# A change to a kernel

A Trainium2 kernel in Tile. Each change is traced through the code before it is run; then its result is given, and at the end why.

## The inputs

From the reference program:

~~~python
D_MODEL = 1024
BATCH = 1
SEQ = 512
DEPTH = 2
GRID_W = 64
CTX_LEN = 256
N_EVEN = (DEPTH + 1) // 2
N_ODD = DEPTH // 2
MIX_W = D_MODEL
EPS = 1e-6
DA_HEADS = 4
DA_V_DIM = (MIX_W // 2) // DA_HEADS
DA_QK_DIM = DA_V_DIM // 2
DA_QK_W = DA_HEADS * 2 * DA_QK_DIM
DA_V_W = DA_HEADS * DA_V_DIM
Q_BLOCK = 128
ROPE_THETA = 10000.0
POOL_WINDOWS = (2, 4, 8, 16)
POOL_W = MIX_W // 2
POOL_GDIM = POOL_W // len(POOL_WINDOWS)
EV_IN_W = 2 * DA_QK_W + DA_V_W + POOL_W
HG_HEAD_DIM = 128
HG_HEADS = MIX_W // HG_HEAD_DIM
HG_CHUNK = 64
HG_IN_W = 5 * MIX_W
D_FF = 2816
CONV_W = 3
kernel_name = "hybrid_diffattn_pool_hgrn2_dit_block"
_drawn_inputs = setup_inputs
def setup_inputs(seed: int = 0) -> dict:
    key = jax.random.key(seed)
    ks = jax.random.split(key, 26)
    f32 = jnp.float32
    def nrm(k, shape, scale):
        return jax.random.normal(k, shape, f32) * scale
    D = D_MODEL
    return {
        "x": nrm(ks[0], (BATCH, SEQ, D), 1.0),
        "c": nrm(ks[1], (BATCH, D), 1.0),
        "ctx": nrm(ks[2], (BATCH, CTX_LEN, D), 1.0),
        "c_ctx": nrm(ks[3], (D,), 1.0),
        "w_mod": nrm(ks[4], (DEPTH, D, 6 * D), 0.5 * D ** -0.5),
        "b_mod": nrm(ks[5], (DEPTH, 6 * D), 0.02),
        "ev_w_in": nrm(ks[6], (N_EVEN, D, EV_IN_W), D ** -0.5),
        "ev_w_out": nrm(ks[7], (N_EVEN, DA_V_W + POOL_W, D), (DA_V_W + POOL_W) ** -0.5),
        "da_lq1": nrm(ks[8], (N_EVEN, DA_QK_DIM), 0.1),
        "da_lk1": nrm(ks[9], (N_EVEN, DA_QK_DIM), 0.1),
        "da_lq2": nrm(ks[10], (N_EVEN, DA_QK_DIM), 0.1),
        "da_lk2": nrm(ks[11], (N_EVEN, DA_QK_DIM), 0.1),
        "da_subln": 1.0 + nrm(ks[12], (N_EVEN, DA_V_W), 0.02),
        "pool_w": nrm(ks[13], (N_EVEN, len(POOL_WINDOWS), POOL_GDIM, POOL_GDIM), POOL_GDIM ** -0.5),
        "pool_scale": 1.0 + nrm(ks[14], (N_EVEN, POOL_W), 0.02),
        "hg_w_in": nrm(ks[15], (N_ODD, D, HG_IN_W), D ** -0.5),
        "hg_w_out": nrm(ks[16], (N_ODD, MIX_W, D), MIX_W ** -0.5),
        "hg_lb_logits": nrm(ks[17], (2, DEPTH, MIX_W), 0.5),
        "hg_norm": 1.0 + nrm(ks[18], (N_ODD, MIX_W), 0.02),
        "ffn_w_up": nrm(ks[19], (DEPTH, D, 2 * D_FF), D ** -0.5),
        "ffn_conv_w": nrm(ks[20], (DEPTH, CONV_W, 2 * D_FF), CONV_W ** -0.5),
        "ffn_conv_b": nrm(ks[21], (DEPTH, 2 * D_FF), 0.02),
        "ffn_w_down": nrm(ks[22], (DEPTH, D_FF, D), D_FF ** -0.5),
        "final_norm": 1.0 + nrm(ks[23], (D,), 0.02),
    }
def setup_inputs(seed=0):
    import zlib
    import numpy as np
    out = dict(_drawn_inputs(seed))
    spreads = {}
    factors = {'da_lq1': 5.851,
     'da_lk1': 64.0,
     'da_lq2': 64.0,
     'da_subln': 28.25,
     'pool_scale': 89.039,
     'hg_lb_logits': 7.671,
     'hg_norm': 151.909,
     'ffn_conv_b': 41.233,
     'final_norm': 25.593,
     'da_lk2': 8.0,
     'ctx': 4.205}
    for name, (base, spread) in spreads.items():
        noise = np.random.default_rng([zlib.crc32(name.encode()), seed]).standard_normal(out[name].shape)
        drawn = base * np.exp(spread * noise) if base else spread * noise
        out[name] = __import__('jax').numpy.asarray(drawn.astype(out[name].dtype))
    for name, factor in factors.items():
        out[name] = (out[name] * factor).astype(out[name].dtype)
    return out
~~~

## The kernel

This version passes the check below. Parts that the changes do not touch are left out, as marked.

~~~python
import math
from contextlib import ExitStack
import numpy as np
import concourse.bass as bass
import concourse.tile as tile
from concourse import mybir
from concourse.masks import make_identity
from concourse._compat import with_exitstack
F32 = mybir.dt.float32
F32R = mybir.dt.float32r
U32 = mybir.dt.uint32
I32 = mybir.dt.int32
# ... lines 13 to 15 left out
PSUM = bass.MemoryType.PSUM
P = 128
D = 1024
KT = D // P
NL = 512
NC = 256
NT = NL + NC
NU = NT + 24
# ... lines 24 to 31 left out
SEGS = ((0, NL), (NL, NC))
LAT = SEGS[:1]
HALF = ((0, NC), (NC, NC))
THIRD = HALF + SEGS[1:]
# ... lines 36 to 41 left out
def constants():
# ... lines 43 to 46 left out
    for p in range(P):
        axis, half, j = (p // 32) % 2, (p // 16) % 2, p % 16
# ... lines 49 to 51 left out
        if half == 0:
# ... lines 53 to 55 left out
    for g, w in enumerate(WINDOWS):
# ... lines 57 to 60 left out
    for n, m in enumerate(LEVELS[2:]):
# ... lines 62 to 66 left out
def run(units):
    for _, unit in units:
        unit()
def mix(units, more):
    total, part = sum(cost for cost, _ in units), sum(cost for cost, _ in more)
    out, more, a, b = [], list(more), 0, 0
    for cost, unit in units:
        out.append((cost, unit))
        a += cost
        while more and b * total < a * part:
            b += more[0][0]
            out.append(more.pop(0))
# ... lines 79 to 82 left out
        at = len(out)
# ... lines 84 to 89 left out
def weave(steps, n, units, power=1.0):
    total, done = sum(cost for cost, _ in units), 0
    units = hoist(units)
    for i in range(n):
        next(steps)
# ... lines 95 to 98 left out
class Net:
    def __init__(self, ctx, tc, a, dbg=None):
# ... lines 101 to 104 left out
        self.np = ctx.enter_context(tc.tile_pool(reuse_waits="tile", name="np", bufs=2))
        self.wp = ctx.enter_context(tc.tile_pool(reuse_waits="tile", name="wp", bufs=3))
# ... lines 107 to 110 left out
        self.auxtag = "aux"
        self.mstag = "pm"
        self.acc = {}
    def t(self, pool, shape, tag, dt=F32, **kw):
        self.n += 1
        return pool.tile(shape, dt, tag=tag, name=f"{tag}_{self.n}", **kw)
    def mm(self, out, lhsT, rhs, start, stop):
        return self.nc.tensor.matmul(out, lhsT=lhsT, rhs=rhs, start=start, stop=stop)
    def load_cols(self, src, c0):
        raw = self.t(self.wp, [P, KT, 256], "raw", bufs=2)
        self.nc.sync.dma_start(raw, src[:, c0:c0 + 256].rearrange("(k p) c -> p k c", p=P))
        return raw
    def load_rows(self, src, r0):
        raw = self.t(self.wp, [P, 2, D], "raw", bufs=2)
        self.nc.sync.dma_start(raw, src[r0:r0 + 256, :].rearrange("(k p) c -> p k c", p=P))
        return raw
    def split(self, view, pool=None, shape=None, tag="w", eng=None, tags=None, bufs=(None, None), follow=()):
        pool = pool or self.wp
        shape = shape or [P, KT, P]
        hi, lo = (self.t(pool, shape, x, F32R, bufs=n) for x, n in zip(tags or (tag + "h", tag + "l"), bufs))
        insts = (self.nc.scalar.activation(hi, view, AF.Copy),
                 (eng or self.nc.vector).tensor_tensor(lo, view, hi.bitcast(F32), op=ALU.subtract))
        for inst, prev in zip(insts, follow):
            self.after(inst, prev)
        return hi, lo
    def col_tiles(self, src, c0, raw=None):
        raw = raw or self.load_cols(src, c0)
        return [self.split(raw[:, :, j * P:(j + 1) * P]) for j in range(2)]
    def row_tiles(self, src, r0, **kw):
        raw = self.load_rows(src, r0)
        return [self.split(raw[:, j, :], shape=[P, D], **kw) for j in range(2)]
    def up(self, w, out, seg, ks=range(KT)):
        o, n = seg
        wh, wl = w
        for k in ks:
# ... lines 146 to 154 stand in the diff
        for i, ((wh, wl), (gh, gl)) in enumerate(zip(ws, gs)):
            if len(gh.shape) == 2:
                gh, gl = gh[:, o:o + n], gl[:, o:o + n]
            elif n < NL:
                gh, gl = gh[:, o // NC, :], gl[:, o // NC, :]
            self.mm(out, wh[:, c], gh, i == 0, False)
            self.mm(out, wh[:, c], gl, False, False)
            self.mm(out, wl[:, c], gh, False, i == len(ws) - 1)
    def xres(self, f, seg):
        o, n = seg
        return self.xl[:, f, o:o + n] if o < NL else self.xc[:, f, :]
    def residual(self, f, out, seg, gate):
        o, n = seg
        cond = 0 if o < NL else 1
        x = self.xres(f, seg)
        self.nc.vector.scalar_tensor_tensor(x, in0=out, scalar=gate[:, f, cond:cond + 1], in1=x,
                                            op0=ALU.mult, op1=ALU.add)
    def warm(self, n, prev=None):
# ... lines 173 to 181 stand in the diff
                nc.sync.dma_start(row, self.a["w_mod_t"][0, (2 * b + j) * P:(2 * b + j + 1) * P, :])
            raws = [self.t(pool, [P, 4, 256], "mraw", bufs=4) for _ in range(2)]
            for half in range(2):
# ... lines 185 to 213 stand in the diff
            last = self.mm(pm[:, 256 + 2 * j:258 + 2 * j], m[:, j * P:(j + 1) * P], self.sel, True, True)
        at = (l * 6 + v) * 8 + 2 * b
        nc.vector.scalar_tensor_tensor(
            self.modc[l, v][:, 2 * b:2 * b + 2, :], in0=pm[:, 256:260].rearrange("p (j c) -> p j c", c=2),
            scalar=1.0 if v in (1, 4) else 0.0, in1=self.colA[:, at:at + 2].unsqueeze(2).to_broadcast([P, 2, 2]),
            op0=ALU.add, op1=ALU.add)
        return last
    def mod_units(self, l, vs):
        raws = []
        def load(v, b):
            raws.append(self.load_cols(self.a["w_mod"][l], v * D + b * 256))
        def unit(v, b):
            if b == 0:
                self.modc[l, v] = self.t(self.cp, [P, KT, 2], f"mod{l}{v}")
            raw = raws.pop()
            self.mod_block(l, v, b, (raw[:, 0:4, :], raw[:, 4:8, :]), self.t(self.ps, [P, NL], "mm"))
        return [x for v in vs for b in range(4)
                for x in ((0.1, lambda v=v, b=b: load(v, b)), (0.8, lambda v=v, b=b: unit(v, b)))]
    def row_mod(self, l, v, f, row, conds):
        nc = self.nc
        if f == 0:
            self.modc[l, v] = self.t(self.cp, [P, KT, 2], f"mod{l}{v}")
        m = self.modc[l, v]
        for cond in range(conds):
            junk = self.t(self.np, [P, NL], "sq").bitcast(mybir.dt.bfloat16)
            nc.vector.scalar_tensor_tensor(junk, in0=row, scalar=1.0, in1=self.cb[:, cond, :], op0=ALU.mult, op1=ALU.mult,
                                           accum_out=m[:, f, cond:cond + 1])
        if f == KT - 1:
            bias = self.colA[:, (l * 6 + v) * 8:(l * 6 + v) * 8 + 8]
            for cond in range(conds):
                nc.vector.scalar_tensor_tensor(m[:, :, cond], in0=m[:, :, cond], scalar=1.0 if v in (1, 4) else 0.0,
                                               in1=bias, op0=ALU.add, op1=ALU.add)
    def row_units(self, l, vs):
        raws = []
        def load(v, f):
            raws.append(self.t(self.wp, [P, 2, D], "raw", bufs=2))
            r0 = (v * KT + f) * P
            self.nc.sync.dma_start(raws[-1], self.a["w_mod_t"][l, r0:r0 + 2 * P, :].rearrange("(k p) c -> p k c", p=P))
        def unit(v, f):
            self.row_mod(l, v, f, raws[-1][:, f % 2, :], 2)
        return [x for v in vs for f in range(0, KT, 2)
                for x in ((0.1, lambda v=v, f=f: load(v, f)), (0.1, lambda v=v, f=f: unit(v, f)), (0.1, lambda v=v, f=f: unit(v, f + 1)))]
    def mods(self, items, pool):
        raws, todo = [], [(l, v, f) for l, v in items for f in range(KT)]
        def load(n):
            while todo and len(raws) < n:
                l, v, f = todo.pop(0)
                raws.append((self.t(pool, [P, D], "mraw", bufs=3), l, v, f))
                r0 = (v * KT + f) * P
                self.nc.sync.dma_start(raws[-1][0], self.a["w_mod_t"][l, r0:r0 + P, :])
        load(2)
        yield
        while raws:
            load(3)
            row, l, v, f = raws.pop(0)
            self.row_mod(l, v, f, row, 1 if l == 1 and v > 1 else 2)
# ... lines 270 to 274 left out
    def drain(self):
        for _ in self.bg:
            pass
    def setup(self, sp):
        nc, a, cp = self.nc, self.a, self.cp
        self.ident = self.t(cp, [P, P], "ident")
        make_identity(nc, self.ident)
# ... lines 282 to 287 left out
        self.sel = self.t(self.xcp, [P, 2], "sel")
        nc.vector.tensor_reduce(self.sel, self.ident.rearrange("p (j c) -> p c j", c=32)[:, 0:2, :], axis=AX.X, op=ALU.add)
        self.xl = self.t(cp, [P, KT, NL], "xl")
        self.xc = self.t(self.xcp, [P, KT, NC], "xc")
        self.hh = self.t(cp, [P, KT, NT], "hh", F32R)
        self.hl = self.t(cp, [P, KT, NT], "hl", F32R)
        self.loaded = nc.scalar.preload_act_table_set("natural_log_exp_and_others")
        cc = self.t(sp, [P, 2, KT], "cc", bufs=1)
        nc.sync.dma_start(cc, a["cols"][:, 0:16].rearrange("p (c k) -> p c k", c=2))
        self.cols = self.t(cp, [P, 504], "cols")
        nc.scalar.dma_start(self.cols, a["cols"][:, 16:520])
        self.colA, self.colC = self.cols[:, 0:120], self.cols[:, 120:504]
        self.cs = self.t(self.xcp, [P, KT, 32], "cs")
        nc.vector.memset(self.cs, 0.0)
        e = self.t(sp, [P, 2, KT], "e", bufs=1)
        self.after(nc.scalar.activation(e, cc, AF.Exp, scale=-1.0), self.loaded)
        nc.vector.tensor_scalar(e, e, scalar1=1.0, scalar2=None, op0=ALU.add)
        nc.vector.reciprocal(e, e)
        nc.vector.tensor_tensor(self.cs[:, :, 0:2].rearrange("p k c -> p c k"), cc, e, op=ALU.mult)
        self.gain = self.t(cp, [P, 4], "gain")
        nc.vector.tensor_scalar(self.gain, self.colA[:, 96:100], scalar1=(1.0 - LINIT) * 0.5 ** 0.5, scalar2=None, op0=ALU.mult)
    def conv_col(self, l, tap, ft):
        i = (l * 3 + tap) * 44 + ft if tap < 3 else 264 + l * 44 + ft
        return self.colC[:, i:i + 1]
    def rstd(self, out, ms, scale, eps=None):
        self.after(self.nc.scalar.activation(out, ms, AF.Ln, scale=scale, bias=self.eps if eps is None else eps),
                   self.loaded)
        self.nc.scalar.activation(out, out, AF.Exp, scale=-0.5)
    def modulate(self, f, seg, l, v, r, xn):
        nc = self.nc
        o, n = seg
        cond = 0 if o < NL else 1
        sc = self.modc[l, v + 1][:, f, cond:cond + 1]
        sh = self.modc[l, v][:, f, cond:cond + 1]
        hh, hl = (x[:, f, o:o + n] for x in (self.hh, self.hl))
        first = nc.vector.scalar_tensor_tensor(xn, in0=self.xres(f, seg), scalar=sc, in1=r, op0=ALU.mult, op1=ALU.mult)
        if f == 0 and o == 0:
            self.xn0 = first
        nc.scalar.activation(hh, xn, AF.Identity, bias=sh)
        return nc.vector.scalar_tensor_tensor(hl, in0=xn, scalar=sh, in1=hh.bitcast(F32), op0=ALU.add, op1=ALU.subtract)
    def first_norm(self):
        tc, nc, a = self.tc, self.nc, self.a
        with ExitStack() as s:
            sp = s.enter_context(tc.tile_pool(reuse_waits="tile", name="sp", bufs=2))
            self.setup(sp)
            W, raws = a["ev_w_in"][0], {}
            def load_x(dst, src, f, n):
                nc.sync.dma_start(dst[:, f:f + n, :], src[f * P:(f + n) * P, :].rearrange("(k p) t -> p k t", p=P))
            for i in range(4):
                load_x(self.xl, a["x_t"], 2 * i, 2)
# ... lines 338 to 367 stand in the diff
                raw = raws[b][:, b % 2]
                for a0 in (1, 0):
                    nc.sync.dma_start(raw[:, :, a0, :], W[2 * b * P:2 * (b + 1) * P, 512 * a0:512 * a0 + 256].rearrange("(k p) c -> p k c", p=P))
# ... lines 371 to 406 stand in the diff
        for i, n in enumerate(("da_lq1", "da_lk1", "da_lq2", "da_lk2")):
            nc.sync.dma_start(pr[:, i, :], a[n].to_broadcast([P, 64]))
        pd = self.t(self.np, [P, 8, 64], "tmp")[:, :2, :]
        self.after(nc.vector.tensor_tensor(pd, pr[:, 0::2, :], pr[:, 1::2, :], op=ALU.mult), self.modulated)
        s = self.t(self.np, [P, 2], "sq")
        nc.vector.tensor_reduce(s, pd, axis=AX.X, op=ALU.add)
        e = self.t(self.np, [P, 2], "sq")
        self.after(nc.scalar.activation(e, s, AF.Exp), self.loaded)
        self.lam = self.t(pool, [P, 1], "lam")
        nc.vector.tensor_tensor(self.lam, e[:, 0:1], e[:, 1:2], op=ALU.subtract)
        nc.vector.tensor_scalar(self.lam, self.lam, scalar1=LINIT, scalar2=None, op0=ALU.add)
    def even_mixer(self):
        tc, nc, a = self.tc, self.nc, self.a
        with ExitStack() as s:
            kp = s.enter_context(tc.tile_pool(reuse_waits="tile", name="ev", bufs=1))
            tp = s.enter_context(tc.tile_pool(reuse_waits="tile", name="evt", bufs=2))
            self.kp, self.tmp = kp, tp
            self.mmbufs = 2
            self.c0 = self.t(kp, [P, N_C0], "c0")
            self.pw = self.t(kp, [P, 4, P], "pw")
            self.params_even(kp, tp)
            self.auxtag, self.mstag = "mm", "o"
            self.v = self.t(kp, [P, 6, 512], "v")
            W, Wo = a["ev_w_in"][0], a["ev_w_out"][0]
            q, k = {}, {}
            v0 = self.v_units(W, 0, self.load_cols(W, 1024))
            nc.sync.dma_start(self.c0, a["cst"][:, 0:N_C0])
            nc.sync.dma_start(self.pw, a["pool_w"][0].rearrange("g c d -> c g d"))
            for j in range(2):
                k[j] = self.t(tp, [P, NT], "k", bufs=2)
                nc.scalar.activation(k[j], self.k01[j][:, :NT], AF.Copy)
            for j in range(2):
                q[j] = self.t(tp, [P, NT], "q", bufs=4)
                nc.scalar.activation(q[j][:, :NL], self.q01[j], AF.Copy, scale=SC)
            self.psq_stack.close()
            self.pso = s.enter_context(tc.tile_pool(reuse_waits="tile", name="pso", bufs=2, space=PSUM))
            for j in range(2):
                out = self.t(self.ps, [P, NL], "mm")[:, :NC]
                self.up(self.wq[j], out, SEGS[1])
                nc.scalar.activation(q[j][:, NL:], out, AF.Copy, scale=SC)
            attn = self.attention(q, k)
            rows = self.row_units(0, (3, 4))
            run(mix(v0[:3], rows[:3]))
            for j in range(2):
                self.rope(k[j])
            run(mix(v0[3:5], rows[3:6]))
            self.rope(q[0])
            next(attn)
            run(v0[5:6] + rows[6:9])
            self.rope(q[1])
            run(v0[6:] + rows[9:12])
            ds, raws = {}, []
            pools = [self.pool_units(W, g, raws, ds) for g in range(4)]
# ... lines 460 to 463 left out
            weave(attn, 7, mix(mix(first, mods), rows[12:]))
            second = pools[0][0] + mix(pools[1][0][:3], pools[0][1]) + pools[1][0][3:] + mix(pools[2][0][:3], pools[1][1]) + pools[2][0][3:] + mix(pools[3][0][:3], pools[2][1]) + pools[3][0][3:] + mix(outs[:3], pools[3][1]) + outs[3:]
            quads = self.out_quads(Wo)
            cats = [(0.01, lambda h=h: self.to_cat(h, q[h], (0, NT))) for h in range(2)]
            weave(attn, 17, second + quads[:2] + quads[2:] + cats, 1.1)
            next(attn)
            last = self.out_units(Wo, 0, True)
            run(last[:3])
            next(attn)
            run(last[3:])
            self.todo = self.out_proj(a["ev_w_out"][0], 2, self.modc[0, 2], lambda seg: self.norm(seg, 0, 3), THIRD)
            self.tap("mix0")
    def to_cat(self, kt, y, seg):
        o, n = seg
        self.nc.scalar.activation(self.hh[:, kt, o:o + n], y, AF.Copy)
        self.nc.vector.tensor_tensor(self.hl[:, kt, o:o + n], y, self.hh[:, kt, o:o + n].bitcast(F32),
# ... lines 480 to 483 left out
    def acc_add(self, f, seg):
# ... lines 485 to 487 left out
        if f == 0:
            self.acc[o] = self.t(self.np, [P, 2, NC], "acc")
        acc = self.acc[o][:, i, :]
        x = self.xres(f, seg)
        if f < 2:
            nc.scalar.activation(acc, x, AF.Square)
            return
        sq = self.t(self.np, [P, NC], "sq2")
        nc.scalar.activation(sq, x, AF.Square)
        (nc.gpsimd if f in (3, 4, 5) else nc.vector).tensor_tensor(acc, acc, sq, op=ALU.add)
    def segmented(self, segs, body, then, first=3, rate=1, defer=False):
        todo = iter(())
        for seg in segs:
            for f in range(KT):
                body(f, seg)
                if f >= first:
                    for _ in range(1 if f == first else rate):
                        next(todo, None)
            for _ in todo:
# ... lines 507 to 511 left out
        for _ in todo:
            pass
    def norm(self, seg, l, v):
        o, n = seg
        ms = self.t(self.pso if self.mstag == "o" else self.ps, [P, NL], self.mstag, bufs=self.mmbufs if self.mstag == "mm" else 1)[:, :n]
        for i in range(2):
            self.mm(ms, self.ones, self.acc[o][:, i, :], i == 0, i == 1)
        r = self.acc[o][:, 0, :]
        self.rstd(r, ms, 1.0 / D)
        nc, cond = self.nc, 0 if o < NL else 1
        yield
        for f in range(KT):
            sc = self.modc[l, v + 1][:, f, cond:cond + 1]
            sh = self.modc[l, v][:, f, cond:cond + 1]
            hh, hl = (x[:, f, o:o + n] for x in (self.hh, self.hl))
            x = self.xres(f, seg)
            xn = self.t(self.np, [P, NL], "sq")[:, :n]
            nc.vector.scalar_tensor_tensor(xn, in0=x, scalar=sc, in1=r, op0=ALU.mult, op1=ALU.mult)
            nc.scalar.activation(hh, xn, AF.Identity, bias=sh)
            nc.vector.scalar_tensor_tensor(hl, in0=xn, scalar=sh, in1=hh.bitcast(F32), op0=ALU.add, op1=ALU.subtract)
            yield
    def ffn_pre(self, l):
        nc, Wu = self.nc, self.a["ffn_w_up"][l]
        ra, rg = self.load_cols(Wu, 0), self.load_cols(Wu, DFF)
        ws = []
        self.pre = (ra, rg, ws)
        for raw, j in ((ra, 0), (rg, 0), (ra, 1)):
            eng = nc.gpsimd if l and ws else nc.vector
            ws.append(self.split(raw[:, :, j * P:(j + 1) * P], eng=eng))
            yield
    def odd_pre(self):
        W = self.a["hg_w_in"][0]
        raw = self.load_cols(W, D)
        ws = [self.split(raw[:, 4 * i:4 * i + 4, :], shape=[P, 4, 256]) for i in range(2)]
        raw = self.load_cols(W, 2048)
        self.pre = (ws, raw, self.split(raw[:, :, 0:P]))
    def ffn(self, l, segs):
        tc, nc, a = self.tc, self.nc, self.a
        with ExitStack() as s:
            tp = s.enter_context(tc.tile_pool(reuse_waits="tile", name=f"ff{l}", bufs=2))
            ps = s.enter_context(tc.tile_pool(reuse_waits="tile", name=f"psf{l}", bufs=2, space=PSUM))
            self.tmp, self.ps = tp, ps
# ... lines 554 to 560 left out
            prev = None
            for c in range(FT // 2):
# ... lines 563 to 568 left out
                if prev is not None:
                    self.ffn_down(l, Wd, *prev, segs)
                prev = (c, gs)
            self.loaded = nc.scalar.preload_act_table_set("natural_log_exp_and_others")
            self.after(self.loaded, self.last_silu)
            if l == 0:
                self.todo = self.ffn_down(l, Wd, *prev, THIRD, lambda seg: self.norm(seg, 1, 0), self.odd_pre, True)
                self.drain()
            else:
                self.ffn_last(l, Wd, *prev)
            self.tap(f"ffn{l}")
    def ffn_down(self, l, Wd, c, gs, segs, then=None, pre=None, defer=False):
        ws = self.row_tiles(Wd, c * 256, **({"pool": self.tmp, "tag": "d", "bufs": (4, 4)} if l == 0 and c > 8 else {}))
        if pre:
            pre()
        def body(f, seg):
            out = self.t(self.ps, [P, NL], "mm", bufs=self.mmbufs)[:, :seg[1]]
# ... lines 586 to 591 left out
    def first_gated(self, l, segs):
        nt = segs[-1][0] + segs[-1][1]
        ra, rg, ws = self.pre
        ws = list(zip((0, FT, 1), ws))
        cs = {i: self.t(self.tmp, [P, nt], "cv", bufs=4) for i, _ in ws}
        for seg in segs:
            o, n = seg
            outs = [self.t(self.ps, [P, NL], "mm", bufs=self.mmbufs)[:, :n] for _ in ws]
            for p in range(0, n, NC):
                for (i, w), out in zip(ws, outs):
                    self.up(w, out[:, p:p + NC], (o + p, NC))
                    if l or i == 1:
                        for _ in self.todo:
                            pass
            for (i, _), out in zip(ws, outs):
                self.conv(l, i, cs[i], out, seg)
        gs = [self.gate(cs[0], cs[FT])]
        i, w = FT + 1, self.split(rg[:, :, P:2 * P])
        cs[i] = self.t(self.tmp, [P, nt], "cv", bufs=4)
        for seg in segs:
            out = self.t(self.ps, [P, NL], "mm", bufs=self.mmbufs)[:, :seg[1]]
            self.up(w, out, seg)
            self.conv(l, i, cs[i], out, seg)
        return gs + [self.gate(cs[1], cs[i])]
    def gated(self, l, ft, wa, wg, segs):
        nt = segs[-1][0] + segs[-1][1]
        ws = ((ft, wa), (FT + ft, wg))
        cs = [self.t(self.tmp, [P, nt], "cv", bufs=4) for _ in ws]
        for seg in segs:
            outs = [self.t(self.ps, [P, NL], "mm", bufs=self.mmbufs)[:, :seg[1]] for _ in ws]
            for (_, w), out in zip(ws, outs):
                self.up(w, out, seg)
            for (i, _), c, out in zip(ws, cs, outs):
                self.conv(l, i, c, out, seg)
        return self.gate(*cs)
    def conv(self, l, i, c, out, seg):
        o, n = seg
        self.nc.scalar.activation(c[:, o:o + n], out, AF.Identity, scale=self.conv_col(l, 1, i), bias=self.conv_col(l, 3, i))
        for d, s, tap in ((1, 0, 0), (0, 1, 2)):
            self.nc.vector.scalar_tensor_tensor(
                c[:, o + d:o + n - s], in0=out[:, s:n - d], scalar=self.conv_col(l, tap, i),
                in1=c[:, o + d:o + n - s], op0=ALU.mult, op1=ALU.add)
    def gate(self, ca, cg):
        self.last_silu = self.nc.scalar.activation(cg, cg, AF.Silu)
        self.nc.vector.tensor_tensor(ca, ca, cg, op=ALU.mult)
        return self.split(ca, self.tmp, list(ca.shape), "g", bufs=(4, 4))
    def ffn_last(self, l, Wd, c, gs):
        nc = self.nc
        ws = self.row_tiles(Wd, c * 256, pool=self.tmp, tag="d")
        ms = self.t(self.ps, [P, 4], "pm", bufs=1)
        r = self.t(self.tmp, [P, 4], "rf", bufs=1)
        outs, late = {}, []
        def square(f, h):
            self.acc_add(f, HALF[h])
            xs = self.t(self.tmp, [P, NC], "xs", bufs=6)
            nc.vector.tensor_scalar(xs, self.xres(f, HALF[h]), scalar1=self.colA[:, 112 + f:113 + f], scalar2=None, op0=ALU.mult)
            return f, h, xs
        def total(h, j):
            for i in range(2):
                acc = self.acc[h * NC][:, j, i * P:(i + 1) * P]
                self.mm(ms[:, 2 * h + i:2 * h + i + 1], acc, self.ones[:, 0:1], i + j == 0, i + j == 2)
        def turn(f, h, xs):
            if f == KT - 1:
                total(h, 0)
            for i in range(2):
                t, at = 2 * h + i, slice(i * P, (i + 1) * P)
                if f % 4 == 0:
                    outs[t, f // 4] = self.t(self.ps, [P, NL], "mm", bufs=self.mmbufs)
                nc.tensor.transpose(outs[t, f // 4][:, f % 4 * P:(f % 4 + 1) * P], in_=xs[:, at], identity=self.ident)
            if f == KT - 1:
                total(h, 1)
        def store(h):
            rh = r[:, 2 * h:2 * h + 2]
            self.rstd(rh, ms[:, 2 * h:2 * h + 2], 1.0 / D)
            yield
            for t in (2 * h, 2 * h + 1):
                y = self.t(self.tmp, [P, D], "yo", bufs=4)
                for i in range(2):
                    to = y[:, i * NL:(i + 1) * NL]
                    if h and i:
                        nc.vector.tensor_scalar(to, outs[t, i], scalar1=r[:, t:t + 1], scalar2=None, op0=ALU.mult)
# ... lines 673 to 677 left out
        for h in range(2):
            for f in range(KT):
                out = self.t(self.ps, [P, NL], "mm", bufs=self.mmbufs)[:, :NC]
                self.down(ws, gs, f, out, HALF[h])
                self.residual(f, out, HALF[h], self.modc[l, 5])
                late.append(square(f, h))
                if len(late) > 4:
                    turn(*late.pop(0))
# ... lines 686 to 688 left out
        for _ in todo:
            pass
        for x in late:
            turn(*x)
        for _ in store(1):
            pass
    def bounds(self):
# ... lines 696 to 703 left out
        nc.vector.tensor_tensor(m, e[:, :, 0, :], e[:, :, 1, :], op=ALU.add)
        nc.vector.reciprocal(m, m)
        self.lb = self.t(self.cp, [P, 2, 8], "lb")
        nc.vector.tensor_tensor(self.lb, e[:, :, 1, :], m, op=ALU.mult)
        self.oml = self.t(self.cp, [P, 2, 8], "oml")
        nc.vector.tensor_scalar(self.oml, self.lb, scalar1=-1.0, scalar2=1.0, op0=ALU.mult, op1=ALU.add)
        self.noml = self.t(self.cp, [P, 2, 8], "noml")
        nc.vector.tensor_scalar(self.noml, self.oml, scalar1=-1.0, scalar2=None, op0=ALU.mult)
    def odd_mixer(self):
        tc, nc, a = self.tc, self.nc, self.a
        with ExitStack() as s:
            kp = s.enter_context(tc.tile_pool(reuse_waits="tile", name="od", bufs=1))
            tp = s.enter_context(tc.tile_pool(reuse_waits="tile", name="odt", bufs=1))
            ps = s.enter_context(tc.tile_pool(reuse_waits="tile", name="ps2", bufs=2, space=PSUM))
            self.kp, self.tmp, self.ps = kp, tp, ps
            self.mstag, self.mmbufs, self.pso = "o", 3, ps
# ... lines 720 to 724 left out
            q, fs, V = {}, {}, {}
            vz = [self.odd_start(V, fs) if hp == 0 else self.hg_v(W, hp, V) + self.hg_z(W, hp, fs) for hp in range(4)]
            vz[0] += self.hg_z(W, 0, fs)
# ... lines 728 to 731 left out
            self.weave([self.hgrn(h, q, fs, V) for h in range(8)],
# ... lines 733 to 735 left out
            self.after(self.loaded, self.last_sigmoid)
            self.todo = self.odd_out(Wo, 3, lambda seg: self.norm(seg, 1, 3))
            for _ in self.pre_steps:
                pass
            self.tap("mix1")
    def weave(self, heads, fills):
        active = []
        for slot in range(8 * len(heads) + 8):
            if slot % 8 == 0 and slot < 8 * len(heads):
                active.append(heads[slot // 8])
            at = min(slot // 16, len(fills) - 1)
            if slot == 16 * at:
                units, total, done = hoist(fills[at]), sum(cost for cost, _ in fills[at]), 0
                first, last = slot, 16 * at + 16 if at + 1 < len(fills) else 8 * len(heads) + 8
            now = list(active)
            for i, head in enumerate(now):
                if next(head, None) is None:
                    active.remove(head)
                part = (slot + (i + 1) / len(now) - first) / (last - first)
# ... lines 755 to 759 left out
    def odd_out(self, Wo, hp, then=None):
        gs, ws = [], []
        def cat():
            if then:
                raw = self.load_rows(Wo, hp * 256)
                ws.append(self.split(raw[:, 0, :], shape=[P, D]))
                ws.append(self.split(raw[:, 1, :], self.tmp, [P, D], tags=("V", "q"), bufs=(2, 3)))
            for h in (2 * hp, 2 * hp + 1):
                i = 2 * (h % 4)
                ch, cl = (x[:, i:i + 2, NL:NT] for x in (self.hh, self.hl))
# ... lines 770 to 772 left out
                gs.append((ch, cl))
# ... lines 774 to 777 left out
        def body(f, seg):
            out = self.t(self.ps, [P, NL], "mm", bufs=3)[:, :seg[1]]
# ... lines 780 to 788 left out
        return [(0.01, cat)] + [(1, lambda f=f: body(f, LAT[0])) for f in range(KT)]
    def odd_start(self, V, fs):
        units = self.hg_v(None, 0, V)
        _, raw, w = self.pre
        units[0][1]()
        f = fs[0] = self.t(self.tmp, [P, 2, NT], "f", bufs=4)
        for i, seg in enumerate(THIRD):
# ... lines 796 to 798 left out
            if i != 1:
                out = self.t(self.ps, [P, NL], "mm", bufs=self.mmbufs)
            self.up(w, out[:, i % 2 * NC:(i % 2 + 1) * NC], seg)
            for _ in self.todo:
# ... lines 803 to 807 left out
    def hg_v(self, W, hp, V):
        ws, out = [], []
        def prep():
            if hp == 0:
                ws.extend(self.pre[0])
            else:
                raw = self.load_cols(W, D + hp * 256)
                ws.extend([self.split(raw[:, 4 * i:4 * i + 4, :], shape=[P, 4, 256]) for i in range(2)])
            V[hp] = self.t(self.tmp, [P, 6, 256], "V", bufs=2)
        def unit(t):
            i = t % 2
            if i == 0:
                out.append(self.t(self.ps, [P, NL], "mm", bufs=3))
# ... lines 821 to 824 left out
    def cols_units(self, W, c0, done, segs=LAT, raw=None, js=range(2)):
        ws, out, raws = {}, {}, [raw] if raw else []
        def prep(j):
            if not raws:
                raws.append(self.load_cols(W, c0))
            ws[j] = self.split(raws[0][:, :, j * P:(j + 1) * P])
        def unit(j, seg, half):
            if half == 0:
                out[seg] = self.t(self.ps, [P, NL], "mm", bufs=self.mmbufs)[:, :seg[1]]
            self.up(ws[j], out[seg], seg, range(4 * half, 4 * half + 4))
            if half:
                done(j, seg, out[seg])
        units = []
        for j in js:
            units.append((0, lambda j=j: prep(j)))
            units += [(seg[1] / NC, lambda j=j, seg=seg, half=half: unit(j, seg, half)) for seg in segs for half in range(2)]
        return units
    def silu(self, dst, out):
        sg = self.t(self.np, [P, NL], "sq")
        self.last_sigmoid = self.nc.scalar.activation(sg, out, AF.Sigmoid)
        self.nc.vector.tensor_tensor(dst, out, sg, op=ALU.mult)
    def hg_z(self, W, hp, fs):
        units = []
        for d in range(2):
            def done(j, seg, out, d=d):
                h = 2 * hp + j
                o, n = seg
                if h not in fs:
                    fs[h] = self.t(self.tmp, [P, 2, NT], "f", bufs=4)
                self.nc.scalar.activation(fs[h][:, d, o:o + n], out, AF.Sigmoid)
            more = (self.pre[1], (1,)) if hp + d == 0 else (None, range(2))
            units += self.cols_units(W, 2048 + d * 1024 + hp * 256, done, SEGS, *more)
# ... lines 857 to 863 left out
    def hg_g(self, W, hp):
        def done(j, seg, out):
# ... lines 866 to 869 left out
            else:
                g = self.t(self.np, [P, NL], "tmp")
                self.silu(g, out)
                self.nc.vector.tensor_tensor(self.ys[h], self.ys[h], g, op=ALU.mult)
        return self.cols_units(W, 4096 + hp * 256, done)
    def after(self, inst, prev):
        if prev is not None:
            self.tc.add_manual_dep(inst.ins, prev.ins.name, mybir.DependencyInfo(
                mybir.DependencyClass.NoSync, mybir.DependencyReason.DATA), reason="table set order")
# ... lines 879 to 881 left out
    def newton(self, r, x, tmp):
        nc = self.nc
        nc.vector.tensor_scalar(r.bitcast(I32), x.bitcast(I32), scalar1=1, scalar2=None, op0=ALU.logical_shift_right)
        nc.vector.tensor_scalar(r.bitcast(I32), r.bitcast(I32), scalar1=-1.0, scalar2=float(0x5f3759df),
                                op0=ALU.mult, op1=ALU.add)
        for _ in range(3):
            nc.vector.scalar_tensor_tensor(tmp, in0=x, scalar=-0.5, in1=r, op0=ALU.mult, op1=ALU.mult)
            nc.vector.tensor_tensor(tmp, tmp, r, op=ALU.mult)
            last = nc.vector.scalar_tensor_tensor(r, in0=tmp, scalar=1.5, in1=r, op0=ALU.add, op1=ALU.mult)
        return last
    def hgrn(self, h, qs, fs, Vs):
        nc, tmp, ps = self.nc, self.tmp, self.ps
        q, f, V = qs[h], fs[h], Vs[h // 2][:, :, h % 2 * P:(h % 2 + 1) * P]
        k = self.t(tmp, [P, 2, NT], "k", bufs=2)
        for d in range(2):
            oml, noml, lb = (x[:, d, h:h + 1] for x in (self.oml, self.noml, self.lb))
            nc.scalar.activation(k[:, d, :], f[:, d, :], AF.Identity, scale=noml, bias=oml)
            nc.vector.tensor_scalar(f[:, d, :], f[:, d, :], scalar1=oml, scalar2=lb, op0=ALU.mult, op1=ALU.add)
        kd = self.t(self.np, [P, NL], "tmp")
        nc.vector.tensor_tensor(kd, k[:, 0, :NL], k[:, 1, :NL], op=ALU.add)
        nc.vector.tensor_tensor(kd, kd, q[:, 1, :], op=ALU.mult)
        nc.vector.tensor_tensor(q[:, 0, :], q[:, 1, :], f[:, 1, :NL], op=ALU.mult)
        nc.vector.tensor_tensor(q[:, 1, :], q[:, 1, :], f[:, 0, :NL], op=ALU.mult)
        yield True
        w = self.t(ps, [P, 4, P], "lv")[:, :, :32]
# ... lines 907 to 910 left out
        A32 = self.t(tmp, [P, 4, 32], "D", bufs=2)
        nc.vector.tensor_tensor(A32, w, self.mask[:, 168:200].unsqueeze(1).to_broadcast([P, 4, 32]), op=ALU.mult)
        yield True
        for i, m in reversed(list(enumerate(LEVELS))):
            lv = self.t(ps, [P, 4, P], "lv")
            if m == 64:
                for c in range(4):
                    a, b = (slice(c * P + x, c * P + x + m) for x in (0, m))
# ... lines 919 to 922 left out
            elif m == 32:
# ... lines 924 to 929 left out
                A4, D4, L4 = A.rearrange("p c (b t) -> p c b t", b=4), A32.unsqueeze(2), lv.unsqueeze(2)
                full = [P, 4, 4, 32]
                nc.gpsimd.tensor_copy(A4, D4.to_broadcast(full))
                mask = self.mask[:, 160:164].bitcast(U32).unsqueeze(1).unsqueeze(3).to_broadcast(full)
                nc.vector.copy_predicated(A4, mask, L4.to_broadcast(full))
            else:
                lv = lv[:, :, :32]
                km = self.t(self.np, [P, NL], "acc")
# ... lines 938 to 946 left out
                mask = self.mask[:, (i - 2) * 32:(i - 1) * 32].bitcast(U32).unsqueeze(1).to_broadcast([P, 4, 32])
                nc.vector.copy_predicated(A32, mask, lv)
            x = self.view(k, 0, [(NT + m, 2), (2 * m, NT // (2 * m)), (1, m)])
            nc.vector.tensor_tensor(x, x, self.view(f, 2 * m - 1, [(NT - m, 2), (2 * m, NT // (2 * m)), (0, m)]),
# ... lines 951 to 958 left out
        tiles = [(d, c) for d in range(2) for c in order[d]]
        S = self.t(tmp, [P, 2, 4, P], "S")
        prev = None
        for b in range(0, 13, 4):
# ... lines 963 to 976 left out
            prev = tiles[b:b + 4]
# ... lines 978 to 993 left out
        for c in range(4):
            sq = self.t(self.np, [P, P], "sq2")
# ... lines 996 to 1021 left out
        raw = self.load_rows(W, kt * P)
        ws = [[], []]
# ... lines 1024 to 1038 left out
        ws = []
# ... lines 1040 to 1049 left out
        ws = {}
# ... lines 1051 to 1063 left out
    def qk_units(self, W, c0, blk, xs, raw=None, rope=False):
        tag, bufs = ("q", 4) if c0 == 0 else ("k", 2)
# ... lines 1066 to 1082 left out
    def v_units(self, W, blk, raw=None):
        ws, out = [], []
# ... lines 1085 to 1095 left out
    def tok_proj(self, ws, t, out):
        for k in range(KT):
            hh, hl = (h[:, k, t * P:(t + 1) * P] for h in (self.hh, self.hl))
            wh, wl = (w[:, k % 4, :] for w in ws[k // 4])
# ... lines 1100 to 1103 left out
    def pool_units(self, W, g, raws, ds):
        nc = self.nc
        us, ws = [], []
# ... lines 1107 to 1124 left out
        def add(step):
# ... lines 1126 to 1146 left out
        steps = [(0.01, start)] + [(0.01, lambda step=step: add(step)) for step in range(1, g + 1)] + [(0.01, finish)]
        return units, steps
    def pool_out(self, g, d):
        for seg in SEGS:
# ... lines 1151 to 1155 left out
    def scaled_cat(self, kt, y, seg, scale):
        o, n = seg
        hh, hl = (x[:, kt, o:o + n] for x in (self.hh, self.hl))
        self.nc.scalar.activation(hh, y, AF.Copy, scale=scale)
# ... lines 1160 to 1171 left out
    def attention(self, q, k):
        prev, fin = None, []
# ... lines 1174 to 1181 left out
        for h in range(HEADS):
            for o, n in SEGS:
                seg = {"h": h, "o": o, "n": n, "out": q[h]}
                for qt in range(n // P):
# ... lines 1186 to 1194 left out
                    prev = cur
# ... lines 1196 to 1217 left out
    def roots(self, fin):
        nc = self.nc
        for seg in fin:
            if "r" not in seg:
                ms, r, nw, ok = seg["st"]
# ... lines 1223 to 1227 left out
    def scores(self, t, st, m):
        nc = self.nc
        seg, qt = t["seg"], t["qt"]
# ... lines 1231 to 1234 left out
        sc = self.t(self.psa, [P, 1024], "sc")[:, :nk]
        qs = slice(seg["o"] + qt * P, seg["o"] + (qt + 1) * P)
        for c in range(0, nk, NL):
            w = min(NL, nk - c)
            ks = slice(k0 + c, k0 + c + w)
# ... lines 1240 to 1242 left out
        nc.vector.tensor_reduce(mx, sc, axis=AX.X, op=ALU.max, negate=True)
        p = self.t(self.tmp, [P, NU], "p", bufs=4)[:, :nk]
        nc.scalar.activation(p, sc, AF.Exp, bias=mx, accum_out=seg["sums"][:, qt, m:m + 1])
# ... lines 1246 to 1267 left out
    def values(self, t, fin):
        seg, qt = t["seg"], t["qt"]
# ... lines 1270 to 1273 left out
        acc, k0 = seg["acc"][:, qt, :], seg["o"] // P if seg["o"] else 0
        parts = [aT[:, c:c + P] for aT in t["aT"] for c in range(0, aT.shape[1], P)]
# ... lines 1276 to 1303 left out
def hybrid_kernel(ctx, tc, a, dbg=None):
    net = Net(ctx, tc, a, dbg)
    with tc.tile_pool(reuse_waits="tile", name="xcp", bufs=1) as net.xcp:
        with tc.tile_pool(reuse_waits="tile", name="psa", bufs=2, space=PSUM) as net.psa:
            with tc.tile_pool(reuse_waits="tile", name="psm", bufs=2, space=PSUM) as net.ps:
                net.psq_stack = ExitStack()
                net.psq = net.psq_stack.enter_context(tc.tile_pool(reuse_waits="tile", name="psq", bufs=2, space=PSUM))
# ... lines 1311 to 1338 left out
~~~

## The check

Each version is built for the chip and then run in the instruction-level simulator with its race detector on. The run must end, and the outputs must be finite and agree with the reference within bounds. A version can fail by a data race, a semaphore race, a deadlock, NaN or inf, wrong values, a read of memory that it has not written, or a refusal by the build. The simulator fills memory that was never written with NaN and refuses most reads of bytes that still belong to an earlier tile. Tile gives a tile its slot at its first write; tiles of one tag take their slots in the order in which the code first writes them, while other ready work may be reordered; a deadlock over slots is found when the kernel is built.

## Change 1, to the kernel above

~~~diff
--- before.py
+++ after.py
@@ -146,9 +146,10 @@
             hh, hl = self.hh[:, k, o:o + n], self.hl[:, k, o:o + n]
             self.mm(out, wh[:, k, :], hh, k == 0, False)
             self.mm(out, wh[:, k, :], hl, False, False)
-            self.mm(out, wl[:, k, :], hh, False, k == KT - 1)
+            last = self.mm(out, wl[:, k, :], hh, False, k == KT - 1)
         if ks[-1] == KT - 1:
             self.step()
+        return last
     def down(self, ws, gs, f, out, seg):
         o, n = seg
         c = slice(f * P, (f + 1) * P)
@@ -173,9 +174,16 @@
         out = self.t(self.ps, [P, NL], "mm")
         for i in range(n):
             self.after(self.nc.tensor.transpose(out[:, i % 4 * P:(i % 4 + 1) * P], in_=self.ident, identity=self.ident), prev)
-    def first_mods(self, pool, cb, modulate, project, late, weights, splits):
+    def first_mods(self, pool, cb, weights, late, splits, modulate, project, squares):
         nc = self.nc
         shift, scale = self.modc[0, 0], self.modc[0, 1] = [self.t(self.cp, [P, KT, 2], f"mod0{v}") for v in range(2)]
+        def row_sums(b, rows, cond):
+            for j, row in enumerate(rows):
+                junk = self.t(pool, [P, D], "junk", mybir.dt.bfloat16, bufs=1)
+                nc.vector.scalar_tensor_tensor(junk, in0=row, scalar=1.0, in1=cb[:, cond, :], op0=ALU.mult, op1=ALU.mult,
+                                               accum_out=shift[:, 2 * b + j, cond:cond + 1])
+            s = shift[:, 2 * b:2 * b + 2, cond]
+            nc.vector.tensor_tensor(s, s, self.colA[:, 2 * b:2 * b + 2], op=ALU.add)
         for b in range(4):
             rows = [self.t(pool, [P, D], "mrow", bufs=4) for _ in range(2)]
             for j, row in enumerate(rows):
@@ -185,29 +193,36 @@
                 r0, c0 = half * 4 * P, D + b * 256
                 nc.sync.dma_start(raws[half], self.a["w_mod"][0, r0:r0 + 4 * P, c0:c0 + 256].rearrange("(k p) c -> p k c", p=P))
             raw = weights(b)
+            if b == 1:
+                late()
+            row_sums(b, rows, 0)
+            last = project(b - 1, 0, 1) if b else None
+            last = self.mod_block(0, 1, b, raws, self.t(self.ps, [P, NL], "mm"), last)
             if b == 0:
-                late()
-            for j, row in enumerate(rows):
-                for cond in range(2):
-                    junk = self.t(pool, [P, D], "junk", mybir.dt.bfloat16, bufs=1)
-                    nc.vector.scalar_tensor_tensor(junk, in0=row, scalar=1.0, in1=cb[:, cond, :], op0=ALU.mult, op1=ALU.mult,
-                                                   accum_out=shift[:, 2 * b + j, cond:cond + 1])
-            s = shift[:, 2 * b:2 * b + 2, :]
-            nc.vector.tensor_tensor(s, s, self.colA[:, 2 * b:2 * b + 2].unsqueeze(2).to_broadcast([P, 2, 2]), op=ALU.add)
-            sel = self.mod_block(0, 1, b, raws, self.t(self.ps, [P, NL], "mm"))
-            if b == 0:
-                self.warm(14, sel)
-            modulate(b)
+                self.warm(14, last)
+            modulate(b, 0)
             splits(b, raw, 1)
             splits(b, raw, 0)
             if b:
-                project(b - 1)
-        project(3)
-    def mod_block(self, l, v, b, raws, pm):
+                project(b - 1, 0, 0)
+            row_sums(b, rows, 1)
+            if b == 1:
+                squares()
+                modulate(0, 1)
+            if b:
+                modulate(b, 1)
+            if b == 2:
+                project(0, 1, 1)
+            if b > 1:
+                project(b - 1, 1, 1)
+        project(3, 0, 1)
+        project(3, 0, 0)
+        project(3, 1, 1)
+    def mod_block(self, l, v, b, raws, pm, prev=None):
         nc = self.nc
         for half in range(2):
             for j in range(4):
-                self.mm(pm[32 * j:32 * j + 32, :256], self.cs[:, 4 * half + j, :], raws[half][:, j, :], half == 0, half == 1)
+                self.after(self.mm(pm[32 * j:32 * j + 32, :256], self.cs[:, 4 * half + j, :], raws[half][:, j, :], half == 0, half == 1), prev)
         m = self.t(self.np, [P, NC], "sq2")
         self.mcopy = nc.scalar.activation(m, pm[:, :256], AF.Copy)
         for j in range(2):
@@ -338,30 +353,31 @@
             cb = self.cb = self.t(self.xcp, [P, 2, D], "cb")
             bcs = []
             for cond in range(2):
-                bc = self.t(self.psa, [P, 1024], "sc")
+                bcs.append(self.t(self.psa, [P, 1024], "sc"))
                 for f in range(KT):
-                    self.mm(bc[:, f * P:(f + 1) * P], self.cs[:, f, cond:cond + 1].to_broadcast([P, P]), self.ident, True, True)
-                bcs.append(bc)
+                    self.mm(bcs[-1][:, f * P:(f + 1) * P], self.cs[:, f, cond:cond + 1].to_broadcast([P, P]), self.ident, True, True)
             self.warm(12)
             mss = [self.t(self.psq, [P, NL], "q0", bufs=2) for _ in range(2)]
             accs, rs = [self.t(sp, [P, D], f"acc{i}", bufs=1) for i in range(2)], self.t(sp, [P, NT], "rs", bufs=1)
-            def squares(x, acc, steps, seg, planes, ms):
+            def squares(x, acc, steps, seg, planes, ms, prev):
                 o, n = seg
                 for i in range(steps):
                     sq = acc if i == 0 else self.t(sp, [P, D], "sqx", bufs=2)
                     self.squared = nc.scalar.activation(sq, x[:, planes * i:planes * (i + 1), :].rearrange("p k t -> p (k t)"), AF.Square)
+                    self.after(self.squared, prev)
                     if i:
-                        self.summed = nc.vector.tensor_tensor(acc, acc, sq, op=ALU.add)
+                        nc.vector.tensor_tensor(acc, acc, sq, op=ALU.add)
                 for i in range(planes):
                     self.mm(ms[:, :n], self.ones, acc[:, i * n:(i + 1) * n], i == 0, i == planes - 1)
                 self.rstd(rs[:, o:o + n], ms[:, :n], 1.0 / D)
-            squares(self.xl, accs[0], 4, SEGS[0], 2, mss[0])
+            squares(self.xl, accs[0], 4, SEGS[0], 2, mss[0], None)
             for cond in range(2):
                 self.after(nc.scalar.activation(cb[:, cond, :], bcs[cond], AF.Copy), self.squared)
             wk = [self.t(sp, [P, KT, 256], x, F32R, bufs=1) for x in ("wkh", "wkl")]
-            wq = [[self.t(self.wp, [P, KT, P], x, F32R) for x in ("wh", "wl")] for _ in range(2)]
-            ws = {(0, j): [x[:, :, j * P:(j + 1) * P] for x in wk] for j in range(2)}
-            ws.update({(1, j): wq[j] for j in range(2)})
+            self.wq = [[self.t(self.wp, [P, KT, P], x, F32R) for x in ("wh", "wl")] for _ in range(2)]
+            ws = [self.wq, [[x[:, :, j * P:(j + 1) * P] for x in wk] for j in range(2)]]
+            self.k01 = [self.t(self.psa, [P, 1024], "sc") for _ in range(2)]
+            self.q01 = [self.t(self.psq, [P, NL], "q0", bufs=2) for _ in range(2)]
             def weights(b):
                 if b % 2 == 0:
                     raws[b] = raws[b + 1] = self.t(self.wp, [P, 2, 2, 2, 256], "raw", bufs=2)
@@ -371,36 +387,26 @@
                 return raw
             def splits(b, raw, a0):
                 ks = slice(2 * b, 2 * b + 2)
-                parts = [([x[:, ks, :] for x in wq[j]], raw[:, :, 0, j * P:(j + 1) * P]) for j in range(2)]
+                parts = [([x[:, ks, :] for x in self.wq[j]], raw[:, :, 0, j * P:(j + 1) * P]) for j in range(2)]
                 for dst, src in [([x[:, ks, :] for x in wk], raw[:, :, 1, :])] if a0 else parts:
                     self.after(nc.scalar.activation(dst[0], src, AF.Copy), None if b else self.mcopy)
                     self.after(nc.vector.tensor_tensor(dst[1], src, dst[0].bitcast(F32), op=ALU.subtract), None if b else self.xn0)
-            self.k01 = [self.t(self.psa, [P, 1024], "sc") for _ in range(2)]
-            self.q01 = [self.t(self.psq, [P, NL], "q0", bufs=2) for _ in range(2)]
             def late():
                 for i in range(2):
                     load_x(self.xc, a["ctx_t"], 4 * i, 4)
-            def modulate(b):
-                fs = (2 * b, 2 * b + 1)
-                xn = [self.t(sp, [P, NT], "xn", bufs=3) for _ in fs]
-                for seg in SEGS:
-                    if b == 0 and seg[0]:
-                        squares(self.xc, accs[1], 2, seg, 4, mss[1])
-                    x = slice(seg[0], seg[0] + seg[1])
-                    for i, f in enumerate(fs):
-                        self.modulated = self.modulate(f, seg, 0, 0, rs[:, x], xn[i][:, x])
-            def project(b):
-                for i in range(2):
-                    for f in (2 * b, 2 * b + 1):
-                        for seg in SEGS:
-                            for j in range(2):
-                                o, n = seg
-                                if i == 0:
-                                    self.up(ws[i, j], self.k01[j][:, o:o + n], seg, (f,))
-                                elif o == 0:
-                                    self.up(ws[i, j], self.q01[j], seg, (f,))
-            self.first_mods(sp, cb, modulate, project, late, weights, splits)
-            self.wq = [ws[1, j] for j in range(2)]
+            def modulate(b, s):
+                o, n = SEGS[s]
+                for f in (2 * b, 2 * b + 1):
+                    xn = self.t(sp, [P, n], f"xn{s}", bufs=3)
+                    self.modulated = self.modulate(f, SEGS[s], 0, 0, rs[:, o:o + n], xn)
+            def project(b, s, a0):
+                o, n = SEGS[s]
+                for f in (2 * b, 2 * b + 1):
+                    for j in range(2):
+                        last = self.up(ws[a0][j], self.k01[j][:, o:o + n] if a0 else self.q01[j], SEGS[s], (f,))
+                return last
+            self.first_mods(sp, cb, weights, late, splits, modulate, project,
+                            lambda: squares(self.xc, accs[1], 2, SEGS[1], 4, mss[1], self.modulated))
     def params_even(self, pool, tmp):
         nc, a = self.nc, self.a
         pr = self.t(self.np, [P, 8, 64], "tmp")[:, :4, :]
~~~

### Trace

1. The diff, hunk by hunk.
- `up` returns its last matmul.
- `first_mods`: new argument order; `row_sums(b, rows, cond)` splits the shift sums by condition; `late()` moves from b==0 to b==1; `project` and `modulate` are split by segment and reordered. Touches tags "mrow", "mraw" (4 slots each), "junk", "raw" (2), "mm".
- `mod_block` takes `prev` and adds a NoSync edge on TensorE.
- `bcs` is appended directly; the matmuls are unchanged.
- `squares` takes `prev`; `self.summed` is dropped; `self.wq`, `k01` ("sc") and `q01` ("q0") are declared earlier; `ws` becomes a list.
- `modulate(b, s)` uses tags "xn0" and "xn1"; `project(b, s, a0)`; the context `squares` is passed as a lambda.

2. Indices of `ws`. `ws[0]` is `self.wq`, `ws[1]` holds the `wk` slices. `project` writes `k01[j]` when `a0` is 1 and `q01[j]` when it is 0. `splits(b, raw, 1)` fills `wk` from `raw[:, :, 1, :]`, and `splits(b, raw, 0)` fills `wq`. Keys meet key weights and queries meet query weights. `project(·, 1, 0)` is never called, so `q01` only receives 512 columns.

3. Calls in program order.
- b=0: row_sums(0,c0), mod_block, warm, modulate(0,0), splits, row_sums(0,c1).
- b=1: late, row_sums(1,c0), project(0,0,1), mod_block, modulate(1,0), splits, project(0,0,0), row_sums(1,c1), squares, modulate(0,1), modulate(1,1).
- b=2: row_sums(2,c0), project(1,0,1), mod_block, modulate(2,0), splits, project(1,0,0), row_sums(2,c1), modulate(2,1), project(0,1,1), project(1,1,1).
- b=3: row_sums(3,c0), project(2,0,1), mod_block, modulate(3,0), splits, project(2,0,0), row_sums(3,c1), modulate(3,1), project(2,1,1).
- Tail: project(3,0,1), (3,0,0), (3,1,1).

The three streams (latent keys, latent queries, context keys) each cover blocks 0, 1, 2, 3 in order, so f runs 0 to 7. `k == 0` starts each group and `k == KT - 1` ends it. `self.step()` fires on f=7 for 2 j × 3 streams, 6 times, the count the old loop gave. Its body is left out.

4. Writers before readers. `modulate(b, 0)` reads `shift[:, f, 0]`, written by `row_sums(b, rows, 0)` earlier in the trip, and `scale[:, f, 0]` from `mod_block`. `modulate(0, 1)` reads `shift[:, 0:2, 1]` (trip 0), `xc` (`late()` at the top of trip 1) and `rs[:, 512:768]` (`squares()` on the line before). `project(0,1,1)` in trip 2 reads `hh[:, 0:2, 512:768]` from trip 1. `project(1,1,1)` reads planes 2 and 3 from `modulate(1,1)`. `project(b-1,0,1)` reads `wk` planes split in trip b-1. Each read has an earlier writer under the same name.

5. Bias add. `s = shift[:, 2b:2b+2, cond]` is [128, 2] with step 2, added to `colA[:, 2b:2b+2]`, also [128, 2], both SBUF from partition 0. It runs once per (b, cond), after both `accum_out` writes. Each of the 16 columns gets its bias exactly once.

6. Accumulation groups in `k01[j]`. Do the two open groups clear each other's bits? The Trainium skill, "PSUM — Partial Sum Buffer", states that a starting matmul clears the written-bits of the one 2 KiB bank that holds its output. The tile is [128, 1024] fp32, 4096 bytes, two banks. Latent columns 0:512 are bytes 0 to 2047 and context columns 512:768 are bytes 2048 to 3071. The context start in trip 2 touches only the second bank, so the latent partial sums keep adding. Each `q01[j]` is one bank with one group.

7. Slots of "sc" (2). `bcs[0]` and `bcs[1]` take both and are released by the copies into `cb`, which follow `self.squared` of the latent call, before the loop. `k01[0]` and `k01[1]` are first written in trip 1. Nothing in those copies waits on a projection.

8. Slots of "q0" (2). This is the order that moved. Old first writes: `mss[0]`, `mss[1]` (trip 0), `q01[0]`, `q01[1]` (trip 1). New first writes, from step 3: `mss[0]` before the loop, then `q01[0]` and `q01[1]` in `project(0, 0, 0)`, then `mss[1]` inside `squares()`, later in trip 1. `mss[1]` is declared early, but a slot is given at first write, and tiles of a tag are first written in code order.
- `mss[0]` takes slot A and is released after the `Ln` in `rstd`.
- `q01[0]` and `q01[1]` take A and B.
- `mss[1]` needs a third slot and must wait for a release of `q01[0]` or `q01[1]`.

9. When is `q01[j]` released? Its last accessor is `nc.scalar.activation(q[j][:, :NL], self.q01[j], AF.Copy, scale=SC)` in `even_mixer`, after `project(3, 0, 0)`. Can that be reached without `mss[1]`? It needs `modulate(2,0)` and `modulate(3,0)`, hence the rows of trips 2 and 3.
- "mrow" has 4 slots at two a trip. Trip 2 needs trip 0's pair, released after `row_sums(0, c1)`. Trip 3 needs trip 1's pair, released after `row_sums(1, c1)`. Both read `cb`, the rows, `colA` and their own `shift` columns, and do not wait on `mss[1]`.
- "xn0" is separate from "xn1", so latent modulation is not held by context tiles.
- `shift`, `hh` and `hl` slices differ by column.

The latent matmul stream could therefore finish if it is reordered ahead of the stalled context work. The matmuls alone give no cycle.

10. The copy itself. It writes `q[j]`, tag "q" in pool `tp` ("evt"), opened in `even_mixer`. `first_norm` closes pool `sp` on leaving its `ExitStack`, while `accs[1]`, `rs`, the "xn1" tiles and `wk` of `sp` are still needed by the stalled context work. `tp` alone holds "k" 2×3072, "q" 4×3072 and "p" 4×3168 bytes, 31104 in total, and `kp` holds `v` at 12288 bytes. `sp` holds `wk` 16384, "mrow" 16384, "mraw" 16384, `accs` 8192 and more. With `xl`, `xc`, `hh`, `hl` (73728), "raw" (16384) and `cb` (8192) resident, the later pools would take the stack position that `sp` gave up. Then `q[j]` cannot be written until the tiles of `sp` on its own bytes are released. The call sequence of `hybrid_kernel` and the pool placement are left out, so this link rests on the pool scoping that is printed.

The chain runs as follows. `mss[1]` waits on the release of `q01`. That release waits on the copy into `q[j]`. The copy waits on space of `sp`. That space likely waits on tiles among `accs[1]`, `rs` and `wk`, whose last readers wait on `mss[1]`. The code also places the `k[j]` copies, which read the context columns of `k01`, ahead of the `q[j]` copies on ScalarE, though they are of another tag and could be reordered.

11. Manual edges. `after(mm, prev)` points from `mod_block(b)` to the last matmul of `project(b-1,0,1)`, which is earlier in program order and depends only on trip b-1. With `prev` None, `after` adds nothing. `after(self.squared, self.modulated)` ties a ScalarE square to the VectorE instruction ending `modulate(1,0)`. The data on `xc` and `accs[1]` is still tracked by tile access, so the edge only adds order, and it points backward.

12. Space and leftovers. "xn" was 3×3072 = 9216 bytes. "xn0" plus "xn1" is 3×2048 + 3×1024 = 9216, the same. `self.xn0` and `self.mcopy` are set in trip 0 before `splits`. No printed line reads `self.summed`; a reader in the omitted lines cannot be excluded.

13. Weighing. Values, banks, operands and first reads close in steps 2 to 7. The one fault is the "q0" tag: three tiles must be live in two slots, because `q01[0]` and `q01[1]` hold both from trip 1 until `even_mixer`, and `mss[1]` is first written between. The only escape is a copy into a later pool that runs before the context work ends, which step 10 finds unlikely. The forecast is a slot deadlock reported when the kernel is built.

Verdict before the run: it deadlocks (chance of passing: 14 in 100).

### Result

The version deadlocked.

~~~text
DeadlockException: Deadlock detected!
Tile q0_20_147 (needed by I-321, InstMatmult from kernel.py::118) is waiting for a slot of tag 'q0' of pool 'psq' (bufs=2); all of that tag's slots are held by q0_35_175, q0_36_176.
Tile wh_116_672 (needed by I-674, InstActivation from kernel.py::131) is waiting for a slot of tag 'wh' of pool 'wp' (bufs=3); all of that tag's slots are held by wh_114_668, wh_29_169, wh_31_171.
Tile raw_130_774 (needed by I-775, InstDMACopy from kernel.py::266) is waiting for a slot of tag 'raw' of pool 'wp' (bufs=2); all of that tag's slots are held by raw_107_600, raw_119_701.
If the tiles on a line above must be live at the same time, raise bufs= for their tag or give some of them another tag.
  line 1341, in kernel: with tile.TileContext(nc) as tc:
~~~

## Trying a fix

Step 8 already found it: q0_20_147, the second `mss` tile, wanted by I-321, finds both "q0" slots held by q0_35_175 and q0_36_176, the `q01` pair. The context sum needs a short-lived bank outside "q0"; "mm" is the same shape.

~~~diff
--- before.py
+++ after.py
@@ -358,5 +358,5 @@
                     self.mm(bcs[-1][:, f * P:(f + 1) * P], self.cs[:, f, cond:cond + 1].to_broadcast([P, P]), self.ident, True, True)
             self.warm(12)
-            mss = [self.t(self.psq, [P, NL], "q0", bufs=2) for _ in range(2)]
+            mss = [self.t(self.psq, [P, NL], "q0", bufs=2), self.t(self.ps, [P, NL], "mm")]
             accs, rs = [self.t(sp, [P, D], f"acc{i}", bufs=1) for i in range(2)], self.t(sp, [P, NT], "rs", bufs=1)
             def squares(x, acc, steps, seg, planes, ms, prev):
~~~

"q0" now serves `mss[0]`, `q01[0]` and `q01[1]`, and `mss[0]` is free after its `Ln`. In "mm" the context sum is first written between `mod_block` of trips 1 and 2, and neither it nor its `Ln` needs a later "mm" tile. No bank is added. The "wh" and "raw" lines should clear with it. Remaining risks are the ScalarE-to-VectorE edge on `self.squared` and the left-out `step`. Chance of passing: 86 in 100.

The patched version passed the check.

The run confirms that the build ends and the check passes with the context sum in "mm", though the patched version was not run on a chip. The patch cures the fault and keeps the reordering whole. The context sum now shares the two "mm" slots with the `mod_block` tiles. Calling `squares()` before `project(b - 1, 0, 0)` is another place to mend, not run here.

## Why change 1 failed

Tile gives a slot at first write, in code order within a tag, so a tile that is written third in a two-slot tag waits for one of the first two to be released. Before the change, the context `squares` call ran inside `modulate` in trip 0. `mss[1]` was therefore written and read out by its `Ln` before the `q01` tiles needed both slots. After the change the `q01` tiles take both slots first and keep them until the copies into `q[j]` in `even_mixer`, which stand after all the context work of `first_norm` in the code. The message shows that neither slot came free; what held those copies back rests on left-out lines.

On a chip. The build stops while the instructions are being ordered, so no program exists and nothing reaches a chip.

The trace in hindsight. Step 8 decided it, and the first tile line of the message and the passing run bear it out. Steps 2 to 7 hold, and so do the byte counts of steps 10 and 12. Step 10 closes the cycle through pool placement, which is left out; the message names no wait on the space of `sp`, so that link stays a guess. The result settles only that no early `q[j]` copy freed a slot. The trace did not foresee the waits on "wh" and "raw", and they gave no trouble once the context sum had its own slot. The left-out lines noted in steps 3 and 12, the body of `self.step()` and possible readers of `self.summed`, caused no failure: the patched version has the same order of `up` calls, leaves `self.summed` out too, and passes.

To carry over. When a change moves the first write of a tile to a later point, list the first writes of its tag in code order and count live tiles against `bufs`. A tile whose first write comes after tiles of the same tag have taken every slot waits until one of them has had its last use. That wait alone is harmless; it is a deadlock when no such last use can be reached without the waiting tile.
